# A change to a kernel

A Trainium2 kernel in Tile. Each change is traced through the code before it is run; then its result is given, and at the end why.

## The reference

~~~python
import jax, jax.numpy as jnp
from jax import lax
import numpy as np
D_MODEL = 1024
BATCH = 1
SEQ = 1024
DEPTH = 1
HEAD_DIM = 64
DIL_PAIRS = ((128, 1), (512, 4), (2048, 16))
N_DIL_GROUPS = len(DIL_PAIRS)
HEADS_PER_DIL_GROUP = 4
N_DIL_HEADS = N_DIL_GROUPS * HEADS_PER_DIL_GROUP
DIL_WIDTH = N_DIL_HEADS * HEAD_DIM
DIL_OUT_WIDTH = HEADS_PER_DIL_GROUP * HEAD_DIM
N_FOX_HEADS = 8
FOX_WIDTH = N_FOX_HEADS * HEAD_DIM
FOX_BLOCK = 128
N_BRANCHES = 2
D_FF = -(-8 * D_MODEL // (3 * 256)) * 256
RMS_EPS = 1e-6
NEG_INF = -1e30
ATTN_SCALE = HEAD_DIM ** -0.5
IN_COLS = 3 * DIL_WIDTH + 3 * FOX_WIDTH + N_FOX_HEADS + N_BRANCHES * D_MODEL
kernel_name = 'hybrid_dilated_fox_gated_block'
def rms_norm(x, g):
    xf = x.astype(jnp.float32)
    y = xf * lax.rsqrt(jnp.mean(xf * xf, axis=-1, keepdims=True) + RMS_EPS)
    return (y * g.astype(jnp.float32)).astype(x.dtype)
def alibi_slopes(n):
    return 2.0 ** (-8.0 * jnp.arange(1, n + 1, dtype=jnp.float32) / n)
def dilated_window_attention(q, k, v, window, dilation, slopes):
    b, s, h, dh = q.shape
    w = window // dilation
    span = w * dilation
    s_pad = -(-s // span) * span
    nb = s_pad // span
    pad = ((0, 0), (0, s_pad - s), (0, 0), (0, 0))
    def to_blocks(t):
        return jnp.pad(t, pad).reshape(b, nb, w, dilation, h, dh)
    def with_prev(t):
        prev = jnp.pad(t, ((0, 0), (1, 0), (0, 0), (0, 0), (0, 0), (0, 0)))[:, :-1]
        return jnp.concatenate([prev, t], axis=2)
    qb = to_blocks(q)
    kw = with_prev(to_blocks(k))
    vw = with_prev(to_blocks(v))
    scores = jnp.einsum('bnqrhd,bnkrhd->bnrhqk', qb, kw,
                        preferred_element_type=jnp.float32) * ATTN_SCALE
    qi = jnp.arange(w)[:, None]
    ki = jnp.arange(2 * w)[None, :] - w
    rel = qi - ki
    glob = jnp.arange(nb)[:, None] * w + ki
    valid = ((rel >= 0) & (rel <= w))[None] & (glob >= 0)[:, None, :]
    bias = -slopes[:, None, None] * (rel * dilation).astype(jnp.float32)[None]
    logits = jnp.where(valid[None, :, None, None], scores + bias[None, None, None], NEG_INF)
    m = jnp.max(logits, axis=-1, keepdims=True)
    p = jnp.exp(logits - m)
    denom = jnp.sum(p, axis=-1, keepdims=True)
    lse = (m + jnp.log(denom))[..., 0]
    o = jnp.einsum('bnrhqk,bnkrhd->bnqrhd', (p / denom).astype(v.dtype), vw,
                   preferred_element_type=jnp.float32)
    out = o.reshape(b, s_pad, h, dh)[:, :s]
    lse = lse.transpose(0, 1, 4, 2, 3).reshape(b, s_pad, h)[:, :s]
    return out, lse
def forgetting_attention(q, k, v, log_f):
    b, s, h, dh = q.shape
    c = jnp.cumsum(log_f, axis=1)
    s_pad = -(-s // FOX_BLOCK) * FOX_BLOCK
    nblk = s_pad // FOX_BLOCK
    qb = jnp.pad(q, ((0, 0), (0, s_pad - s), (0, 0), (0, 0)))
    qb = qb.reshape(b, nblk, FOX_BLOCK, h, dh).transpose(1, 0, 2, 3, 4)
    cqb = jnp.pad(c, ((0, 0), (0, s_pad - s), (0, 0)))
    cqb = cqb.reshape(b, nblk, FOX_BLOCK, h).transpose(1, 0, 3, 2)
    ck = c.transpose(0, 2, 1)
    starts = jnp.arange(nblk) * FOX_BLOCK
    kpos = jnp.arange(s)
    def block(args):
        q_blk, c_blk, start = args
        sc = jnp.einsum('bqhd,bkhd->bhqk', q_blk, k,
                        preferred_element_type=jnp.float32) * ATTN_SCALE
        decay = c_blk[..., None] - ck[:, :, None, :]
        qpos = start + jnp.arange(FOX_BLOCK)
        mask = kpos[None, :] <= qpos[:, None]
        p = jax.nn.softmax(jnp.where(mask, sc + decay, NEG_INF), axis=-1)
        return jnp.einsum('bhqk,bkhd->bqhd', p.astype(v.dtype), v,
                          preferred_element_type=jnp.float32)
    out = lax.map(block, (qb, cqb, starts))
    return out.transpose(1, 0, 2, 3, 4).reshape(b, s_pad, h, dh)[:, :s]
def setup_inputs(seed: int = 0) -> dict:
    key = jax.random.key(seed)
    ks = jax.random.split(key, 13)
    f32 = jnp.float32
    def dense(k, shape, fan_in, gain=1.0):
        return jax.random.normal(k, shape, f32) * (gain * fan_in ** -0.5)
    return {
        'x': jax.random.normal(ks[0], (BATCH, SEQ, D_MODEL), f32),
        'norm_mix_g': 1.0 + 0.01 * jax.random.normal(ks[1], (DEPTH, D_MODEL), f32),
        'w_in': dense(ks[2], (DEPTH, D_MODEL, IN_COLS), D_MODEL),
        'b_fgt': jax.random.uniform(ks[3], (DEPTH, N_FOX_HEADS), f32, 1.0, 4.0),
        'b_gate': 0.01 * jax.random.normal(ks[4], (DEPTH, N_BRANCHES * D_MODEL), f32),
        'w_dil_out': dense(ks[5], (DEPTH, DIL_OUT_WIDTH, D_MODEL), DIL_OUT_WIDTH),
        'w_fox_out': dense(ks[6], (DEPTH, FOX_WIDTH, D_MODEL), FOX_WIDTH),
        'w_out': dense(ks[7], (DEPTH, D_MODEL, D_MODEL), D_MODEL),
        'norm_ffn_g': 1.0 + 0.01 * jax.random.normal(ks[8], (DEPTH, D_MODEL), f32),
        'w_ffn_in': dense(ks[9], (DEPTH, D_MODEL, 2 * D_FF), D_MODEL),
        'w_ffn_down': dense(ks[10], (DEPTH, D_FF, D_MODEL), D_FF),
        'norm_final_g': 1.0 + 0.01 * jax.random.normal(ks[11], (D_MODEL,), f32),
    }
def reference(x, norm_mix_g, w_in, b_fgt, b_gate, w_dil_out, w_fox_out, w_out,
              norm_ffn_g, w_ffn_in, w_ffn_down, norm_final_g):
    b, s, _ = x.shape
    slopes = alibi_slopes(N_DIL_HEADS).reshape(N_DIL_GROUPS, HEADS_PER_DIL_GROUP)
    o1 = DIL_WIDTH
    o2 = 3 * DIL_WIDTH
    o3 = o2 + 3 * FOX_WIDTH
    o4 = o3 + N_FOX_HEADS
    for layer in range(DEPTH):
        h = rms_norm(x, norm_mix_g[layer])
        proj = h @ w_in[layer]
        dil = proj[..., :o2].reshape(b, s, 3, N_DIL_GROUPS, HEADS_PER_DIL_GROUP, HEAD_DIM)
        fox = proj[..., o2:o3].reshape(b, s, 3, N_FOX_HEADS, HEAD_DIM)
        f_logit = proj[..., o3:o4].astype(jnp.float32) + b_fgt[layer]
        gates = jax.nn.sigmoid(proj[..., o4:].astype(jnp.float32) + b_gate[layer])
        g_a, g_b = gates[..., :D_MODEL], gates[..., D_MODEL:]
        outs, lses = [], []
        for g, (window, dilation) in enumerate(DIL_PAIRS):
            o_g, lse_g = dilated_window_attention(dil[:, :, 0, g], dil[:, :, 1, g],
                                                  dil[:, :, 2, g], window, dilation, slopes[g])
            outs.append(o_g)
            lses.append(lse_g)
        alpha = jax.nn.softmax(jnp.stack(lses, axis=0), axis=0)
        o_a = jnp.sum(alpha[..., None] * jnp.stack(outs, axis=0), axis=0)
        y_a = o_a.reshape(b, s, DIL_OUT_WIDTH).astype(x.dtype) @ w_dil_out[layer]
        o_b = forgetting_attention(fox[:, :, 0], fox[:, :, 1], fox[:, :, 2],
                                   jax.nn.log_sigmoid(f_logit))
        y_b = o_b.reshape(b, s, FOX_WIDTH).astype(x.dtype) @ w_fox_out[layer]
        merged = (g_a * y_a + g_b * y_b).astype(x.dtype)
        x = x + merged @ w_out[layer]
        h2 = rms_norm(x, norm_ffn_g[layer])
        gu = h2 @ w_ffn_in[layer]
        x = x + (jax.nn.silu(gu[..., :D_FF]) * gu[..., D_FF:]) @ w_ffn_down[layer]
    return rms_norm(x, norm_final_g)
_drawn_inputs = setup_inputs
def setup_inputs(seed=0):
    import zlib
    import numpy as np
    out = dict(_drawn_inputs(seed))
    spreads = {}
    factors = {'norm_mix_g': 8.0, 'b_gate': 30.178, 'norm_ffn_g': 34.111, 'norm_final_g': 31.996}
    for name, (base, spread) in spreads.items():
        noise = np.random.default_rng([zlib.crc32(name.encode()), seed]).standard_normal(out[name].shape)
        drawn = base * np.exp(spread * noise) if base else spread * noise
        out[name] = __import__('jax').numpy.asarray(drawn.astype(out[name].dtype))
    for name, factor in factors.items():
        out[name] = (out[name] * factor).astype(out[name].dtype)
    return out
~~~

## The kernel

This version passes the check below. Parts that the changes do not touch are left out, as marked.

~~~python
from contextlib import ExitStack
import concourse.bass as bass
import concourse.tile as tile
from concourse import bass_isa, mybir
from concourse.masks import make_identity
from concourse._compat import with_exitstack
F32 = mybir.dt.float32
F32R = mybir.dt.float32r
I32 = mybir.dt.int32
AF = mybir.ActivationFunctionType
ALU = mybir.AluOpType
PSUM = bass.MemoryType.PSUM
P = 128
D = 1024
S = 1024
KT = D // P
NT = S // P
HALF = 512
DH = 64
SCALE = DH ** -0.5
EPS = 1e-6
DIL_W = 768
FOX_W = 512
# ... lines 24 to 26 left out
DFF = 2816
NFF = DFF // P
NEG = -1e30
BIG = 1e33
SLOPES = [2.0 ** (-8.0 * k / 12.0) for k in range(1, 13)]
class Pair:
    def __init__(self, hi, lo):
        self.hi, self.lo = hi, lo
    def __getitem__(self, idx):
        return Pair(self.hi[idx], self.lo[idx])
# ... lines 37 to 53 left out
):
# ... lines 55 to 57 left out
    def pool_of(name, bufs, side="left"):
        return tc.tile_pool(name=name, bufs=bufs, side=side, reuse_waits="tile")
    wpool = ctx.enter_context(tc.tile_pool(name="wpool", bufs=2))
    cpool = ctx.enter_context(tc.tile_pool(name="cpool", bufs=1))
    small = ctx.enter_context(tc.tile_pool(name="small", bufs=4))
    right = ctx.enter_context(tc.tile_pool(name="right", bufs=1, side="right")).tile([P, 88], F32, name="right")
# ... lines 64 to 66 left out
    psd = ctx.enter_context(tc.tile_pool(name="psd", bufs=6, space=PSUM))
    psf = ctx.enter_context(tc.tile_pool(name="psf", bufs=2, space=PSUM))
    dpool = ctx.enter_context(tc.tile_pool(name="dpool", bufs=1, space=bass.MemoryType.DRAM))
    o_dram = dpool.tile([6, P, S], F32, name="o_dram")
    uid = [0]
    def nm(s):
        uid[0] += 1
        return f"{s}_{uid[0]}"
    def pd():
        return psd.tile([P, HALF], F32, tag="d", name=nm("pd"))
    def split(hi, lo, src):
        nc.scalar.activation(out=hi, in_=src, func=AF.Copy)
        return nc.vector.tensor_tensor(out=lo, in0=src, in1=hi.bitcast(F32), op=ALU.subtract)
    def mm3(psum, w, m, start, stop):
        nc.tensor.matmul(psum, w.hi, m.hi, start=start, stop=False)
        nc.tensor.matmul(psum, w.hi, m.lo, start=False, stop=False)
        last_mm[0] = nc.tensor.matmul(psum, w.lo, m.hi, start=False, stop=stop)
    last_mm = [None]
    last_w = [None]
    def load_w(src, kt, n, tag="w", bufs=2, pool=None, chunk=None, rpool=None, rbufs=2, shared=0, between=None):
        pool = pool or wpool
        row = -(-n // P) * P
        hi = pool.tile([P, kt, row], F32R, tag=tag + "h", name=nm("wh"), bufs=bufs)
        lo = pool.tile([P, kt, row], F32R, tag=tag + "l", name=nm("wl"), bufs=bufs)
        chunk = chunk or n
        for c0 in range(0, n, chunk):
            cs = slice(c0, min(n, c0 + chunk))
            own = rpool and c0 >= shared
            raw = (rpool if own else wpool).tile([P, kt, cs.stop - c0], F32, tag="wr", name=nm("wr"),
# ... lines 96 to 102 left out
    ident = cpool.tile([P, P], F32, name="ident")
    make_identity(nc, ident[:])
    ones = cpool.tile([P, P], F32, name="ones")
    epst = cpool.tile([P, 1], F32, name="epst")
    nc.gpsimd.memset(epst[:], EPS)
    def load_gain(pool, g):
        t = pool.tile([P, D], F32, tag="gain", name=nm("gain"), bufs=1)
        nc.scalar.dma_start(out=t[:], in_=g.broadcast_to([P, D]))
        return t
    def rstd(ss, by_sqrt):
        def tiny(n):
            return small.tile([P, 1], F32, tag=n, name=nm(n))
# ... lines 115 to 130 left out
    def norm_transpose(xt, gain, hT, col, pool, by_sqrt, bufs=2):
        hn = pool.tile([P, D], F32, tag="hn", name=nm("hn"), bufs=bufs)
        ss = small.tile([P, 1], F32, tag="ss", name=nm("ss"))
# ... lines 134 to 137 left out
        for k0 in range(0, KT, 4):
            pt = psf.tile([P, HALF], F32, tag="f", name=nm("pt"))
# ... lines 140 to 142 left out
            p4 = pt[:].rearrange("p (k t) -> p k t", k=4)
            split(hT.hi[:, k0:k0 + 4, col:col + P], hT.lo[:, k0:k0 + 4, col:col + P], p4)
    def projT1(w, h2, evac, hh):
        pt = pd()
        for k in range(KT):
            mm3(pt[:], w[:, k], h2[hh][:, k], k == 0, k == KT - 1)
        evac(hh, pt)
    def projT(w, h2, evac, kt=KT):
        pt = [pd(), pd()]
        for k in range(kt):
            for hh in range(2):
                m = h2[hh][:, k]
                nc.tensor.matmul(pt[hh][:], w.hi[:, k], m.hi, start=(k == 0), stop=False)
                nc.tensor.matmul(pt[hh][:], w.hi[:, k], m.lo, start=False, stop=False)
            for hh in range(2):
                m = h2[hh][:, k]
                nc.tensor.matmul(pt[hh][:], w.lo[:, k], m.hi, start=False, stop=(k == kt - 1))
        for hh in range(2):
            evac(hh, pt[hh])
    hT_t = hpool.tile([P, 2, KT, S], F32R, name="hT_t")
    hT_all = Pair(hT_t[:, 0], hT_t[:, 1])
    hT = [hT_all[:, :, hh * HALF:(hh + 1) * HALF] for hh in range(2)]
    g_dram = dpool.tile([2 * KT, P, S], F32, name="g_dram")
    fqk_dram = dpool.tile([2, 4, 2, P, S], F32, name="fqk_dram")
    vf_dram = dpool.tile([NT, P, FOX_W], F32, name="vf_dram")
    dqk_dram = dpool.tile([2, 3, 2, P, S], F32, name="dqk_dram")
    vd_dram = dpool.tile([3, NT, P, 256], F32, name="vd_dram")
    STR = ((1, 4, 8), (1, 8, 8))
    def view(t, r):
        return t.rearrange("p (i r) -> p r i", r=r)
    def ahead(pool, c0, dst, dl=1, sc=1.0):
        pf = [psf.tile([P, HALF], F32, tag="f", name=nm("pf")) for _ in range(2)]
        w = load_w(w_in[:, c0:c0 + P], KT, P)
        for hh in range(2):
            for k in range(KT):
                mm3(pf[hh][:], w[:, k], hT[hh][:, k], k == 0, k == KT - 1)
        n = HALF // dl
        st = pool.tile([P, dl, S // dl], F32, tag="fst", name=nm("fst"), bufs=2)
        for hh in range(2):
            nc.scalar.activation(out=st[:, :, hh * n:(hh + 1) * n], in_=view(pf[hh][:], dl), func=AF.Copy, scale=sc)
        nc.scalar.dma_start(out=dst, in_=st[:].rearrange("p r i -> p (r i)"))
    def dil_cols(u, g, a):
        return a * DIL_W + g * 256 + u * P
    TWOS = [[(0, g, a) for g in range(2)] for a in range(2)]
    BESIDE = [(0, 2, 0), (0, 2, 1)] + [(1, g, a) for g in range(3) for a in range(2)]
    B11, B21 = hT[0][:, :4], hT[0][:, 4:]
    B12, B22 = hT[1][:, :4], hT[1][:, 4:]
    def raw_w(src):
        t = wpool.tile([P, KT, P], F32, tag="wr", name=nm("wr"), bufs=2)
        nc.sync.dma_start(out=t[:], in_=src.rearrange("(k p) c -> p k c", p=P))
        return t
    def pair_of(raw):
        w = Pair(*[wpool.tile([P, KT, P], F32R, tag="w" + n, name=nm("w" + n), bufs=2) for n in "hl"])
        split(w.hi[:], w.lo[:], raw)
        return w
    def left_side(pool, rg, ru, bufs):
        def pair(k, tag, bufs):
            return Pair(*[pool.tile([P, k, P], F32R, tag=tag + n, name=nm("w" + n), bufs=bufs) for n in "hl"])
        def fill(w, raw):
            split(w.hi[:], w.lo[:], raw)
            return w
        g1, g2, u1, u2 = rg[:, :4], rg[:, 4:], ru[:, :4], ru[:, 4:]
        S34, A22, A1 = pair(KT, "s34", 1), pair(4, "a22", bufs), pair_of(rg[:])
        s12 = pool.tile([P, KT, P], F32, tag="s", name=nm("s12"), bufs=2)
# ... lines 207 to 209 left out
        s34 = pool.tile([P, KT, P], F32, tag="s", name=nm("s34"), bufs=2)
        nc.gpsimd.tensor_tensor(out=s34[:, :4], in0=g1, in1=u1, op=ALU.subtract)
        nc.gpsimd.tensor_tensor(out=s34[:, 4:], in0=g2, in1=s12[:, 4:], op=ALU.subtract)
        return A1, S12, fill(S34, s34[:]), fill(A22, u2)
    def prod(bank, a, b, first=False):
        for k in range(4):
            w, m = a[:, k], b[:, k]
            for n, (p, q) in enumerate(((w.hi, m.hi), (w.hi, m.lo), (w.lo, m.hi))):
                last_mm[0] = nc.tensor.matmul(bank[:], p, q, start=first and k == 0 and n == 0,
                                              stop=k == 3 and n == 2, skip_group_check=True)
    def projections(pool, T, c, dst, dls, sc, hl=False):
        T1, T2, T3, T4 = T
        o1, o2 = [pool.tile([P, dl, S // dl], F32, tag="qo", name=nm("qo"), bufs=3) for dl in dls]
        n1, n2 = [HALF // dl for dl in dls]
        cc, v2, v3 = [pool.tile([P, HALF], F32, tag=n, name=nm(n), bufs=1) for n in ("cc", "v2", "v3")]
        A1, S12, S34, A22 = left_side(pool, *[raw_w(w_in[:, c0:c0 + P]) for c0 in c], 1)
        b1, b2, b3 = pd(), pd(), pd()
        def copy(out, bank, r=1):
            nc.scalar.activation(out=out, in_=view(bank[:], r), func=AF.Copy, scale=sc)
        def join(out, bank, other, r=1):
            p, q = view(bank[:], r), view(other[:], r)
            if sc == 1.0:
                nc.vector.tensor_tensor(out=out, in0=p, in1=q, op=ALU.add)
            else:
                nc.vector.scalar_tensor_tensor(out=out, in0=p, scalar=sc, in1=q, op0=ALU.mult, op1=ALU.add)
# ... lines 235 to 249 left out
        for o, d in zip((o2, o1), dst[::-1]):
            flat = o[:].rearrange("p r i -> p (r i)")
            if hl:
                hi = pool.tile([P, S], F32R, tag="qh", name=nm("qh"), bufs=1)
# ... lines 254 to 258 left out
    LAG = 3
# ... lines 260 to 263 left out
    def finish(pool, po, den, o):
        dn = pool.tile([P, HALF], F32, tag="den", name=nm("den"), bufs=1)
        rn = pool.tile([P, HALF], F32, tag="rc", name=nm("rc"), bufs=1)
        nc.scalar.activation(out=rn[:], in_=den[:], func=AF.Ln)
        nc.scalar.activation(out=rn[:], in_=rn[:], func=AF.Exp, scale=-1.0)
        nc.vector.tensor_tensor(out=dn[:], in0=den[:], in1=rn[:], op=ALU.mult)
        nc.vector.scalar_tensor_tensor(out=dn[:], in0=dn[:], scalar=2.0, in1=rn[:],
                                       op0=ALU.subtract, op1=ALU.mult)
        nc.vector.scalar_tensor_tensor(out=o, in0=po[:], scalar=-1.0, in1=dn[:],
                                       op0=ALU.mult, op1=ALU.mult)
    def turns(ops):
        done = []
        for two in zip(*ops[::-1]):
            for o, a, b in two:
                def mm():
                    return nc.tensor.matmul(o, a, b, start=True, stop=True)
                if len(done) < 2:
                    done.append(mm())
                else:
                    with tc.issue_after(done[0].ins), tc.issue_after(done[1].ins):
                        mm()
    lf = cpool.tile([P, NT, 8], F32, name="lf")
    negc = cpool.tile([P, NT, 8], F32, name="negc")
    w0_ctx = pool_of("w0", 1, side="right")
    w0pool = w0_ctx.__enter__()
    def load_wv(w, cols):
        for c0, n, at in cols:
            raw = wpool.tile([P, KT, n], F32, tag="wr" if n == P else "wf", name=nm("wr"), bufs=2 if n == P else 1)
            nc.sync.dma_start(out=raw[:], in_=w_in[:, c0:c0 + n].rearrange("(k p) c -> p k c", p=P))
            last = split(w.hi[:, :, at:at + n], w.lo[:, :, at:at + n], raw[:])
        return last
    with pool_of("foxv", 2) as vpool:
        xts = []
        def load_x():
            i = len(xts)
            if i < NT:
                xts.append(vpool.tile([P, D], F32, tag="xt", name=nm("xt"), bufs=4))
                nc.sync.dma_start(out=xts[i][:], in_=x[i * P:(i + 1) * P, :])
# ... lines 302 to 304 left out
        bg = cpool.tile([P, 16], F32, name="bg")
        bf = cpool.tile([P, 8], F32, name="bf")
# ... lines 307 to 312 left out
        def values(i):
            hh, c = divmod(i * P, HALF)
            st = vpool.tile([P, FOX_W], F32, tag="vst", name=nm("vst"), bufs=2)
            n = 256 if i < 2 else FOX_W
            for c0 in range(0, FOX_W, n):
                pv = pd()
                for k in range(KT):
                    mm3(pv[:, :n], hT[hh][:, k, c:c + P], wv[:, k, c0:c0 + n], k == 0, k == KT - 1)
                nc.vector.tensor_copy(st[:, c0:c0 + n], pv[:, :n])
            nc.gpsimd.dma_start(out=vf_dram[i], in_=st[:])
        for i in range(NT):
# ... lines 324 to 326 left out
            if i == NT - 3:
                w0 = Pair(*[w0pool.tile([P, KT, 264], F32R, name=nm("w0"), bufs=1) for _ in range(2)])
# ... lines 329 to 332 left out
    with pool_of("comb1", 1) as tpool:
        hl = tpool.tile([P, 2, 4, 4, HALF], F32R, name="tT1")
        T1, T2, T3, T4 = T = [Pair(hl[:, 0, i], hl[:, 1, i]) for i in range(4)]
        def form(k0):
            ks = slice(k0, k0 + 2)
            f1, f2, f3, f4 = [wpool.tile([P, 2, HALF], F32, tag=t, name=nm("f"), bufs=2)
                              for t in ("wh", "wh", "wl", "wl")]
            def vec(out, p, q, op=ALU.subtract):
                nc.vector.tensor_tensor(out=out[:], in0=p[:], in1=q[:], op=op)
            def back(out, b):
                vec(out, b.hi[:, ks].bitcast(F32), b.lo[:, ks].bitcast(F32), ALU.add)
            def keep(t, f):
                split(t.hi[:, ks], t.lo[:, ks], f[:])
# ... lines 346 to 357 left out
        with pool_of("dilv", 1) as vpool:
            sts = [vpool.tile([P, 512], F32, name=nm("vst"), bufs=1) for _ in range(2)]
            w12 = Pair(*[vpool.tile([P, KT, 512], F32R, name=nm("wv"), bufs=1) for _ in range(2)])
# ... lines 361 to 408 left out
        with pool_of("proj", 1) as upool:
            cums = [upool.tile([P] + d, F32, name=n, bufs=1) for n, d in (
                ("sums", [2, P]), ("az", [NT * 8]), ("u", [NT * 8]), ("t1", [NT * 8]), ("tot", [NT, 8]))]
            for pr in range(0, 4, 2):
                for a in range(2):
                    c0 = FOX0 + a * FOX_W + pr * P
                    projections(upool, T, (c0, c0 + P), [fqk_dram[a, pr + i] for i in range(2)], (1, 1),
                                (SCALE, 1.0)[a], True)
                if pr == 0:
                    decay(*cums)
            for two in TWOS:
                projections(upool, T, [dil_cols(*t) for t in two], [dqk_dram[t] for t in two],
                            [STR[a][g] for u, g, a in two], (SCALE, 1.0)[two[0][2]])
    f_ctx = pool_of("beside", 1)
    fpool = f_ctx.__enter__()
    R0 = fpool.tile([P, 256], F32, name="R0", bufs=1)
    R1 = fpool.tile([P, 2, 256], F32, name="R1", bufs=1)
    R2 = fpool.tile([P, P], F32, name="R2", bufs=1)
    with pool_of("dilm", 1) as mpool:
        ri = mpool.tile([P, 256], I32, name="ri", bufs=1)
        nc.gpsimd.iota(out=ri[:], pattern=[[1, 256]], base=0, channel_multiplier=-1)
        nc.vector.tensor_copy(R0[:], ri[:])
        nc.vector.tensor_scalar(out=R2[:], in0=R0[:, :P], scalar1=8.0, scalar2=None, op0=ALU.mult)
        nc.gpsimd.affine_select(out=R0[:], in_=R0[:], compare_op=ALU.is_ge, fill=BIG, base=0,
                                pattern=[[1, 256]], channel_multiplier=-1)
# ... lines 434 to 437 left out
        odd = mpool.tile([P, P], I32, name="odd", bufs=1)
        oddf = mpool.tile([P, P], F32, name="oddf", bufs=1)
        nc.vector.tensor_scalar(out=odd[:], in0=ri[:, :P], scalar1=1, scalar2=None, op0=ALU.bitwise_and)
        nc.vector.tensor_copy(oddf[:], odd[:])
        nc.vector.scalar_tensor_tensor(out=R2[:], in0=oddf[:], scalar=BIG, in1=R2[:],
                                       op0=ALU.mult, op1=ALU.add)
        r1 = mpool.tile([P, 2, 256], I32, name="r1", bufs=1)
        nc.gpsimd.iota(out=r1[:], pattern=[[-1, 2], [1, 256]], base=0, channel_multiplier=-2)
        nc.vector.tensor_copy(R1[:], r1[:])
        nc.gpsimd.affine_select(out=R1[:], in_=R1[:], compare_op=ALU.is_ge, fill=BIG, base=0,
                                pattern=[[-1, 2], [1, 256]], channel_multiplier=-2)
        nc.gpsimd.affine_select(out=R1[:], in_=R1[:], compare_op=ALU.is_ge, fill=BIG, base=P,
                                pattern=[[1, 2], [-1, 256]], channel_multiplier=2)
    with pool_of("fox", 1) as spool:
        vf = spool.tile([P, NT, 4, 2, DH], F32, name="vf", bufs=1)
        nc.gpsimd.dma_start(out=vf[:].rearrange("p t a b d -> p t (a b d)"), in_=vf_dram.rearrange("t p c -> p t c"))
        def fox_qk(pool, ql, pr):
            qx = [pool.tile([P, S], F32R, tag=f"qx{e}", name=nm("qx"), bufs=1) for e in range(2)]
            kx = [pool.tile([P, S], F32R, tag=f"kx{e}", name=nm("kx"), bufs=1) for e in range(2)]
            for e in range(2):
                q, k = [fqk_dram[a, pr, :, half[e], :] for a in range(2)]
                for to, src in ((kx, k), (qx, (q[0], q[0]))):
                    for i in range(2):
                        nc.scalar.dma_start(out=to[e][half[i], :].bitcast(F32), in_=src[i])
                nc.scalar.dma_start(out=ql[e][:DH, :].bitcast(F32), in_=q[1])
            return qx, ql, kx
        def fox_scores(pool, qk, h, b):
            qx, ql, kx = qk
            e = h % 2
            nj = 4 * b + 4
            width = [HALF - P * max(0, j - 4 * b) for j in range(nj)]
            off = [sum(width[:j]) for j in range(nj + 1)]
            L = pool.tile([P, off[nj]], F32, tag=f"L{b}", name=nm("L"), bufs=2)
            Mx = pool.tile([P, HALF], F32, tag="Mx", name=nm("Mx"), bufs=4)
            for j in range(nj):
                n = max(width[j], 256)
                qs = slice((b + 1) * HALF - n, (b + 1) * HALF)
                pt = pd()
                kj = kx[e][:, j * P:(j + 1) * P]
                nc.tensor.matmul(pt[:, HALF - n:], kj, qx[e][:, qs], start=True, stop=False)
                nc.tensor.matmul(pt[:, HALF - n:], kj, ql[e][:, qs], start=False, stop=True)
                Lj = L[:, off[j]:off[j + 1]]
                c0 = HALF - width[j]
                nc.scalar.activation(out=Lj, in_=pt[:, c0:], func=AF.Identity,
                                     bias=negc[:, j, h:h + 1])
                if j >= 4 * b:
                    nc.gpsimd.affine_select(out=Lj[:, :P], in_=Lj[:, :P], compare_op=ALU.is_ge,
                                            fill=NEG, base=0, pattern=[[1, P]], channel_multiplier=-1)
                if j == 0:
                    if b == 0:
                        nc.vector.tensor_copy(Mx[:, :P], Lj[:, :P])
                else:
                    prev = L[:, c0:HALF] if j == 1 else Mx[:, c0:]
                    nc.vector.tensor_tensor(out=Mx[:, c0:], in0=prev, in1=Lj, op=ALU.max)
            nc.gpsimd.partition_all_reduce(Mx[:], Mx[:], P, bass_isa.ReduceOp.max)
            return L, Mx, width, off
        def fox_exp(sc, b):
            L, Mx, width, off = sc
            nj = 4 * b + 4
            runs = [(j, j + 2) for j in range(0, 4 * b, 2)] + [(j, j + 1) for j in range(4 * b, nj)]
            for j0, j1 in runs:
# ... lines 499 to 501 left out
                if n == 1:
                    nc.vector.tensor_tensor(out=Lr, in0=Lr, in1=Mx[:, c0:], op=ALU.subtract)
                else:
                    L3 = Lr.rearrange("p (a c) -> p a c", a=n)
                    nc.vector.tensor_tensor(out=L3, in0=L3,
                                            in1=Mx[:].unsqueeze(1).broadcast_to([P, n, HALF]),
                                            op=ALU.subtract)
                nc.scalar.activation(out=Lr, in_=Lr, func=AF.Exp)
            for j in range(1, nj):
                c0 = HALF - width[j]
                if j == 1 and c0:
                    nc.vector.tensor_copy(Mx[:, :c0], L[:, :c0])
                prev = L[:, c0:HALF] if j == 1 else Mx[:, c0:]
                nc.vector.tensor_tensor(out=Mx[:, c0:], in0=prev, in1=L[:, off[j]:off[j + 1]], op=ALU.add)
        def fox_values(pool, scs, pr, b):
            nj = 4 * b + 4
            for sc in scs:
                fox_exp(sc, b)
            po, den = pd(), pd()
            for j in range(nj - 1, -1, -1):
                for e in (1, 0):
                    L, _, width, off = scs[e]
                    nc.tensor.matmul(po[half[e], HALF - width[j]:], vf[:, j, pr, e], L[:, off[j]:off[j + 1]],
                                     start=(j == nj - 1), stop=(j == 0), skip_group_check=True)
            for e in (1, 0):
                nc.tensor.matmul(den[half[e], :], ones[:, :64], scs[e][1][:], start=True, stop=True)
            o = pool.tile([P, HALF], F32, tag="o", name=nm("o"), bufs=2)
            finish(pool, po, den, o[:])
            nc.gpsimd.dma_start(out=o_dram[2 + pr, :, b * HALF:(b + 1) * HALF], in_=o[:])
        with pool_of("foxa", 2) as apool:
            pend = None
            ql = [apool.tile([P, S], F32R, name=f"ql{e}", bufs=1) for e in range(2)]
            for e in range(2):
                nc.gpsimd.memset(ql[e][DH:, :].bitcast(F32), 0.0)
            for pr in range(4):
                qk = fox_qk(apool, ql, pr)
                for b in range(2):
                    unit = [fox_scores(apool, qk, 2 * pr + e, b) for e in range(2)], pr, b
                    if pend:
                        fox_values(apool, *pend)
                    pend = unit
            fox_values(apool, *pend)
    for u, g, a in BESIDE:
        ahead(fpool, dil_cols(u, g, a), dqk_dram[u, g, a], STR[a][g], (SCALE, 1.0)[a])
    with pool_of("dil", 1) as spool:
        vd, last_pv = [None, None, None], [None]
        def load_vd(pool, g):
            vd[g] = pool.tile([P, NT, 2, 2, DH], F32, tag=f"vd{g}", name=nm("vd"), bufs=1)
            nc.gpsimd.dma_start(out=vd[g][:].rearrange("p t a b d -> p t (a b d)"),
                                in_=vd_dram[g].rearrange("t p c -> p t c"))
        load_vd(spool, 0)
        load_vd(spool, 1)
        def dil_qk(pool, u):
            qk = [[None, None] for _ in range(3)]
            for g in range(3):
                for a in range(2):
                    qk[g][a] = pool.tile([P, STR[a][g], S // STR[a][g]], F32, tag=f"qk{g}{a}", name=nm("dqk"), bufs=1)
                    nc.scalar.dma_start(out=qk[g][a][:].rearrange("p r i -> p (r i)"), in_=dqk_dram[u, g, a])
            return qk
        def dil_scores(pool, qk, u, b):
            L0, L2, Mx, L1 = [[pool.tile([P] + d, F32, tag=n, name=nm(n), bufs=bufs) for e in range(2)]
                              for n, d, bufs in (("L0", [NT, P], 3), ("L2", [4, P], 3),
                                                 ("Mx", [HALF], 4), ("L1", [2, 2, 256], 3))]
            def rows(g, a, e):
                return qk[g][a][half[e]]
            for jj in range(2):
                pts = [pd(), pd()]
                ms = [P if j < NT - 1 else 64 for j in range(4 * jj, 4 * jj + 4)]
                turns([[(pts[e][:, i * P:i * P + m], rows(0, 1, e)[:, 0, j * P:(j + 1) * P],
                         rows(0, 0, e)[:, 0, j * P + b:j * P + 2 * m:2])
                        for i, (j, m) in enumerate(zip(range(4 * jj, NT), ms))] for e in range(2)])
                for e in range(2):
                    for a, m, w in ((0, 4, P),) if jj == 0 else ((0, 3, P), (3, 1, 64)):
                        nc.vector.scalar_tensor_tensor(
                            out=L0[e][:, 4 * jj + a:4 * jj + a + m, :w], scalar=-SLOPES[2 * u + e],
                            in0=R0[:, b:2 * w:2].unsqueeze(1).broadcast_to([P, m, w]),
                            in1=pts[e][:, a * P:a * P + m * w].rearrange("p (a c) -> p a c", a=m),
                            op0=ALU.mult, op1=ALU.add)
            pts = [pd(), pd()]
            turns([[(pts[e][:, i * P:(i + 1) * P], rows(2, 1, e)[:, b + 2 * i], rows(2, 0, e)[:, b + 2 * i])
                    for i in range(4)] for e in range(2)])
            for e in range(2):
                nc.vector.scalar_tensor_tensor(
                    out=L2[e][:], in0=R2[:].unsqueeze(1).broadcast_to([P, 4, P]), scalar=-SLOPES[8 + 2 * u + e],
                    in1=pts[e][:].rearrange("p (a c) -> p a c", a=4), op0=ALU.mult, op1=ALU.add)
            for r2 in range(2):
                r = b + 2 * r2
                pts = [pd(), pd()]
                turns([[(pts[e][:, kb * 256:kb * 256 + 256], rows(1, 1, e)[:, r + 4 * kb], rows(1, 0, e)[:, r])
                        for kb in range(2)] for e in range(2)])
                for e in range(2):
                    nc.vector.scalar_tensor_tensor(
                        out=L1[e][:, r2], in0=R1[:], scalar=-4.0 * SLOPES[4 + 2 * u + e],
                        in1=pts[e][:].rearrange("p (k i) -> p k i", k=2), op0=ALU.mult, op1=ALU.add)
            scs = list(zip(L0, L1, L2, Mx))
            for sc in scs:
                over_keys(sc, ALU.max)
                nc.gpsimd.partition_all_reduce(sc[3][:], sc[3][:], P, bass_isa.ReduceOp.max)
            return scs
        def by_query(Mx):
            return (Mx[:].rearrange("p (a c) -> p a c", a=NT), Mx[:].rearrange("p (i r) -> p r i", r=2),
                    Mx[:].rearrange("p (m c) -> p c m", c=4))
        def over_keys(sc, op):
            L0, L1, L2, Mx = sc
            M0, M1, M2 = by_query(Mx)
            nc.vector.tensor_copy(M0[:, 0], L0[:, 0, :64])
            nc.vector.tensor_tensor(out=M0[:, 1:], in0=L0[:, 1:, :64], in1=L0[:, :NT - 1, 64:], op=op)
            nc.vector.tensor_tensor(out=M2, in0=M2, in1=L2[:], op=op)
            for kb in range(2):
                nc.vector.tensor_tensor(out=M1, in0=M1, in1=L1[:, :, kb], op=op)
        def dil_exp(sc):
            L0, L1, L2, Mx = sc
            M0, M1, M2 = by_query(Mx)
            nc.vector.tensor_tensor(out=L0[:, :, :64], in0=L0[:, :, :64], in1=M0, op=ALU.subtract)
            nc.vector.tensor_tensor(out=L0[:, :NT - 1, 64:], in0=L0[:, :NT - 1, 64:], in1=M0[:, 1:],
                                    op=ALU.subtract)
            nc.scalar.activation(out=L0[:, :NT - 1], in_=L0[:, :NT - 1], func=AF.Exp)
            nc.scalar.activation(out=L0[:, NT - 1, :64], in_=L0[:, NT - 1, :64], func=AF.Exp)
            nc.vector.tensor_tensor(out=L2[:], in0=L2[:], in1=M2, op=ALU.subtract)
            nc.scalar.activation(out=L2[:], in_=L2[:], func=AF.Exp)
            for kb in range(2):
                nc.vector.tensor_tensor(out=L1[:, :, kb], in0=L1[:, :, kb], in1=M1, op=ALU.subtract)
            nc.scalar.activation(out=L1[:], in_=L1[:], func=AF.Exp)
            over_keys(sc, ALU.add)
        def dil_values(pool, scs, u, b, o):
            for sc in scs:
                dil_exp(sc)
            po, den = pd(), pd()
            todo = []
            for e in (1, 0):
                L0, L1, L2, _ = scs[e]
                p0, p1, p2 = po[half[e], :], *[po[half[e], :].rearrange(*v, **n) for *v, n in (
                    ("p (i r) -> p r i", dict(r=2)), ("p (m c) -> p c m", dict(c=4)))]
                one = [(p1[:, r2], 1, b + 2 * r2 + 4 * kb, L1[:, r2, kb]) for r2 in range(2) for kb in range(2)]
                one += [(p2[:, c2], 2, b + 2 * c2, L2[:, c2]) for c2 in range(4)]
                for j in range(NT):
                    m = P if j < NT - 1 else 64
                    one.append((p0[:, j * 64:j * 64 + m], 0, j, L0[:, j, :m]))
                todo.append(one)
            n = len(todo[0])
            for i in range(n):
                for e, one in zip((1, 0), todo):
                    dst, g, tt, src = one[i]
                    last_pv[0] = nc.tensor.matmul(dst, vd[g][:, tt, u, e], src, start=(i == 0), stop=(i == n - 1),
                                                  skip_group_check=True)
            for e in (1, 0):
                nc.tensor.matmul(den[half[e], :], ones[:, :64], scs[e][3][:], start=True, stop=True)
            finish(pool, po, den, o[:, b::2])
            if b == 1:
                nc.gpsimd.dma_start(out=o_dram[u], in_=o[:])
        with pool_of("dila", 1) as apool:
            pend = None
            for u in range(2):
                qk = dil_qk(apool, u)
                for b in range(2):
                    scs = dil_scores(apool, qk, u, b)
                    if b == 0:
                        o = apool.tile([P, S], F32, tag="o", name=nm("o"), bufs=1)
                    if not pend:
                        load_vd(apool, 2)
                    unit = scs, u, b, o
                    if pend:
                        dil_values(apool, *pend)
                    pend = unit
            dil_values(apool, *pend)
    for i, (br, dt) in enumerate(merge_order):
        n = br * KT + dt
        with tc.issue_after(last_pv[0].ins) if i == 2 * KT - 1 else ExitStack():
            ahead(fpool, GATE0 + n * P, g_dram[n])
    f_ctx.__exit__(None, None, None)
    with pool_of("gates", 2) as mpool:
        def land():
            return mpool.tile([P, S], F32, tag="land", name=nm("land"), bufs=4)
        ohl = {}
        def load_o(br, c0, n):
            o = Pair(mpool.tile([P, n, S], F32R, name=nm("oh"), bufs=1),
                     mpool.tile([P, n, S], F32R, name=nm("ol"), bufs=1))
            for c in range(n):
                raw = land()
                nc.gpsimd.dma_start(out=raw[:], in_=o_dram[c0 + c])
                split(o.hi[:, c], o.lo[:, c], raw[:])
            ohl[br] = o
        def merge(br, dt):
            gt = land()
            nc.sync.dma_start(out=gt[:], in_=g_dram[br * KT + dt])
            nc.scalar.activation(out=gt[:], in_=gt[:], func=AF.Sigmoid,
                                 bias=bg[:, br * 8 + dt:br * 8 + dt + 1])
            if br == 1:
                ms[dt] = mpool.tile([P, S], F32, tag="m", name=nm("m"), bufs=LAG + 2)
            def evac(hh, pt):
                hs = slice(hh * HALF, (hh + 1) * HALF)
                m, g = ms[dt][:, hs], gt[:, hs]
                if br == 1:
                    nc.vector.tensor_tensor(out=m, in0=pt[:], in1=g, op=ALU.mult)
                else:
                    nc.vector.tensor_tensor(out=g, in0=pt[:], in1=g, op=ALU.mult)
                    nc.vector.tensor_tensor(out=m, in0=m, in1=g, op=ALU.add)
                    split(hT[hh].hi[:, dt], hT[hh].lo[:, dt], m)
            wsrc, kt = ((w_dil_out, 2), (w_fox_out, 4))[br]
            w = load_w(wsrc[:, dt * P:(dt + 1) * P], kt, P)
            projT(w, [ohl[br][:, :, hh * HALF:(hh + 1) * HALF] for hh in range(2)], evac, kt)
        load_o(1, 2, 4)
        ms = {}
        for n, (br, dt) in enumerate(merge_order):
            merge(br, dt)
            if n == 0:
                load_o(0, 0, 2)
    x1_dram = dpool.tile([NT, P, D], F32, name="x1_dram")
    x_ctx = pool_of("xpool", 1, side="right")
    x1 = x_ctx.__enter__().tile([P, NT, D], F32, name="x1")
    with pool_of("wout", 2) as mpool:
        gain2 = load_gain(mpool, norm_ffn_g)
        for c0 in range(0, D, HALF):
# ... lines 715 to 717 left out
                def mms(t, k):
                    mm3(pts[t][:], hT[hh][:, k, t * P:(t + 1) * P], ws[k // 2][:, k % 2], k == 0, k == KT - 1)
                def take(t):
                    xs = x1[:, 4 * hh + t, c0:c0 + HALF]
                    nc.vector.tensor_tensor(out=xs, in0=pts[t][:], in1=xs, op=ALU.add)
                    if c0 > 0:
                        nc.scalar.dma_start(out=x1_dram[4 * hh + t], in_=x1[:, 4 * hh + t, :])
                        norm_transpose(x1[:, 4 * hh + t, :], gain2, hT[hh], t * P, mpool, True, 4)
# ... lines 726 to 745 left out
    a_dram = dpool.tile([NFF, P, S], F32, name="a_dram")
    t_ctx = pool_of("comb", 1)
    tT = t_ctx.__enter__().tile([P, 2, 3, 4, HALF], F32R, name="tT")
    T2, T3, T4 = [Pair(tT[:, 0, i], tT[:, 1, i]) for i in range(3)]
    T1 = B12
    def from_bank(out, bank, other, op=ALU.add):
        nc.vector.tensor_tensor(out=out, in0=bank[:], in1=other[:], op=op)
    PLAIN = 2
    k_ctx = pool_of("keep", 1, side="right")
    f1 = k_ctx.__enter__().tile([P, 4, HALF], F32, name="f1")
    with pool_of("first", 2) as fpool:
        def plain(j):
            sg = [fpool.tile([P, HALF], F32, tag="sg", name=nm("sg")) for _ in range(2)]
            a = fpool.tile([P, S], F32, tag="a", name=nm("a"))
            def evac_g(hh, pt):
                nc.scalar.activation(out=sg[hh][:], in_=pt[:], func=AF.Sigmoid)
                nc.vector.tensor_tensor(out=sg[hh][:], in0=pt[:], in1=sg[hh][:], op=ALU.mult)
            def evac_u(hh, pt):
                nc.vector.tensor_tensor(out=a[:, hh * HALF:(hh + 1) * HALF], in0=pt[:], in1=sg[hh][:],
                                        op=ALU.mult)
# ... lines 766 to 774 left out
        f2, f3, f4 = [fpool.tile([P, 4, HALF], F32, name=nm("f"), bufs=1) for _ in range(3)]
        def vec(out, p, q, op=ALU.subtract):
            nc.vector.tensor_tensor(out=out[:], in0=p[:], in1=q[:], op=op)
        def back(out, b):
            vec(out, b.hi.bitcast(F32), b.lo.bitcast(F32), ALU.add)
# ... lines 780 to 794 left out
    with pool_of("up", 1) as fpool:
        def tmp(n):
            return fpool.tile([P, HALF], F32, tag=n, name=nm(n), bufs=1)
        def up(j):
            A1, S12, S34, A22 = left_side(fpool, *[raw_w(w_ffn_in[:, c:c + P]) for c in (j * P, DFF + j * P)], 2)
            b1, b2, b3 = pd(), pd(), pd()
            a = fpool.tile([P, S], F32, tag="a", name=nm("a"), bufs=2)
# ... lines 802 to 832 left out
    with pool_of("down", 1) as fpool:
        acc = fpool.tile([P, NT, D], F32, name="acc", bufs=1)
        for gi, grp in enumerate(groups):
# ... lines 836 to 844 left out
            for t in range(NT):
                sq = [None, None]
                if last:
                    xf = fpool.tile([P, D], F32, tag="xf", name=nm("xf"), bufs=3)
                if gi == 3:
                    xr = fpool.tile([P, D], F32, tag="xf", name=nm("xr"), bufs=3)
                    nc.gpsimd.dma_start(out=xr[:], in_=x1_dram[t])
                for ch in range(2):
# ... lines 853 to 861 left out
                    if last:
                        sq[ch] = small.tile([P, 1], F32, tag="sq", name=nm("sq"))
# ... lines 864 to 867 left out
                if last:
                    ss = small.tile([P, 1], F32, tag="ss", name=nm("ss"))
# ... lines 870 to 880 left out
_INS = ['x', 'norm_mix_g', 'w_in', 'b_fgt', 'b_gate', 'w_dil_out', 'w_fox_out', 'w_out',
        'norm_ffn_g', 'w_ffn_in', 'w_ffn_down', 'norm_final_g']
_OUTS = [((1, 1024, 1024), 'float32')]
def kernel(**inputs):
# ... lines 885 to 891 left out
    for name in _INS:
        a = _np.ascontiguousarray(inputs[name])
        arrays[f"in_{name}_dram"] = a
        args.append(nc.dram_tensor(f"in_{name}_dram", a.shape, _mybir.dt.from_np(a.dtype), kind="ExternalInput").ap())
    for i, (shape, dtype) in enumerate(_OUTS):
        dt = _mybir.dt.from_np(_np.dtype(dtype))
        args.append(nc.dram_tensor(f"out_{i}_dram", shape, dt, kind="ExternalOutput").ap())
# ... lines 899 to 904 left out
~~~

## The check

Each version is built for the chip and then run in the instruction-level simulator with its race detector on. The run must end, and the outputs must be finite and agree with the reference within bounds. A version can fail by a data race, a semaphore race, a deadlock, NaN or inf, wrong values, a read of memory that it has not written, or a refusal by the build. The simulator fills memory that was never written with NaN and refuses most reads of bytes that still belong to an earlier tile. Tile gives a tile its slot at its first write; tiles of one tag take their slots in the order in which the code first writes them, while other ready work may be reordered; a deadlock over slots is found when the kernel is built. The race detector takes semaphore waits and drains, with what follows from them, as order. Queue order serves between TensorE's matmuls and transposes, except in the row-tile case below; on another engine it does not order a compute instruction's write after an earlier compute instruction's read, whatever the distance. It also counts as data races, when nothing orders them, two engines on one PSUM bank and 32-partition quadrant, reads included; two matmuls from different row tiles of one tiling mode into one bank and quadrant; and two Pool instructions in which different Q7 cores both read or both write the same 16 partitions, the cores being counted from each operand's start partition. A wait on an engine's compute instruction covers its earlier compute instructions. Most reads of SBUF or PSUM bytes last written under another tensor's name are refused, padding included.

## Change 1, to the kernel above

~~~diff
--- before.py
+++ after.py
@@ -448,8 +448,8 @@
                                 pattern=[[-1, 2], [1, 256]], channel_multiplier=-2)
         nc.gpsimd.affine_select(out=R1[:], in_=R1[:], compare_op=ALU.is_ge, fill=BIG, base=P,
                                 pattern=[[1, 2], [-1, 256]], channel_multiplier=2)
-    with pool_of("fox", 1) as spool:
-        vf = spool.tile([P, NT, 4, 2, DH], F32, name="vf", bufs=1)
+    with pool_of("attention", 1) as apool:
+        vf = apool.tile([P, NT, 4, 2, DH], F32, tag="v", name="vf", bufs=1)
         nc.gpsimd.dma_start(out=vf[:].rearrange("p t a b d -> p t (a b d)"), in_=vf_dram.rearrange("t p c -> p t c"))
         def fox_qk(pool, ql, pr):
             qx = [pool.tile([P, S], F32R, tag=f"qx{e}", name=nm("qx"), bufs=1) for e in range(2)]
@@ -528,40 +528,34 @@
             o = pool.tile([P, HALF], F32, tag="o", name=nm("o"), bufs=2)
             finish(pool, po, den, o[:])
             nc.gpsimd.dma_start(out=o_dram[2 + pr, :, b * HALF:(b + 1) * HALF], in_=o[:])
-        with pool_of("foxa", 2) as apool:
-            pend = None
-            ql = [apool.tile([P, S], F32R, name=f"ql{e}", bufs=1) for e in range(2)]
-            for e in range(2):
-                nc.gpsimd.memset(ql[e][DH:, :].bitcast(F32), 0.0)
-            for pr in range(4):
-                qk = fox_qk(apool, ql, pr)
-                for b in range(2):
-                    unit = [fox_scores(apool, qk, 2 * pr + e, b) for e in range(2)], pr, b
-                    if pend:
-                        fox_values(apool, *pend)
-                    pend = unit
-            fox_values(apool, *pend)
-    for u, g, a in BESIDE:
-        ahead(fpool, dil_cols(u, g, a), dqk_dram[u, g, a], STR[a][g], (SCALE, 1.0)[a])
-    with pool_of("dil", 1) as spool:
+        pend = None
+        ql = [apool.tile([P, S], F32R, tag=f"ql{e}", name=f"ql{e}", bufs=1) for e in range(2)]
+        for e in range(2):
+            nc.gpsimd.memset(ql[e][DH:, :].bitcast(F32), 0.0)
+        for pr in range(4):
+            qk = fox_qk(apool, ql, pr)
+            for b in range(2):
+                unit = [fox_scores(apool, qk, 2 * pr + e, b) for e in range(2)], pr, b
+                if pend:
+                    fox_values(apool, *pend)
+                pend = unit
+        for u, g, a in BESIDE:
+            ahead(fpool, dil_cols(u, g, a), dqk_dram[u, g, a], STR[a][g], (SCALE, 1.0)[a])
         vd, last_pv = [None, None, None], [None]
-        def load_vd(pool, g):
-            vd[g] = pool.tile([P, NT, 2, 2, DH], F32, tag=f"vd{g}", name=nm("vd"), bufs=1)
-            nc.gpsimd.dma_start(out=vd[g][:].rearrange("p t a b d -> p t (a b d)"),
+        def load_vd(g):
+            nc.gpsimd.dma_start(out=vd[g].rearrange("p t a b d -> p t (a b d)"),
                                 in_=vd_dram[g].rearrange("t p c -> p t c"))
-        load_vd(spool, 0)
-        load_vd(spool, 1)
         def dil_qk(pool, u):
             qk = [[None, None] for _ in range(3)]
             for g in range(3):
                 for a in range(2):
-                    qk[g][a] = pool.tile([P, STR[a][g], S // STR[a][g]], F32, tag=f"qk{g}{a}", name=nm("dqk"), bufs=1)
+                    qk[g][a] = pool.tile([P, STR[a][g], S // STR[a][g]], F32, tag=f"{'q' if g else 'k'}{'l' if g > 1 else 'x'}{a}",
+                                         name=nm("dqk"), bufs=1)
                     nc.scalar.dma_start(out=qk[g][a][:].rearrange("p r i -> p (r i)"), in_=dqk_dram[u, g, a])
             return qk
         def dil_scores(pool, qk, u, b):
-            L0, L2, Mx, L1 = [[pool.tile([P] + d, F32, tag=n, name=nm(n), bufs=bufs) for e in range(2)]
-                              for n, d, bufs in (("L0", [NT, P], 3), ("L2", [4, P], 3),
-                                                 ("Mx", [HALF], 4), ("L1", [2, 2, 256], 3))]
+            L0, L2, L1 = [[slot(n) for e in range(2)] for n in ("L0", "L2", "L1")]
+            Mx = [pool.tile([P, HALF], F32, tag="Mx", name=nm("Mx"), bufs=4) for e in range(2)]
             def rows(g, a, e):
                 return qk[g][a][half[e]]
             for jj in range(2):
@@ -649,21 +643,36 @@
             finish(pool, po, den, o[:, b::2])
             if b == 1:
                 nc.gpsimd.dma_start(out=o_dram[u], in_=o[:])
-        with pool_of("dila", 1) as apool:
-            pend = None
-            for u in range(2):
-                qk = dil_qk(apool, u)
-                for b in range(2):
-                    scs = dil_scores(apool, qk, u, b)
-                    if b == 0:
-                        o = apool.tile([P, S], F32, tag="o", name=nm("o"), bufs=1)
-                    if not pend:
-                        load_vd(apool, 2)
-                    unit = scs, u, b, o
-                    if pend:
-                        dil_values(apool, *pend)
-                    pend = unit
-            dil_values(apool, *pend)
+        dims = dict(L0=[NT, P], L2=[4, P], L1=[2, 2, 256])
+        ring = {n: [apool.tile([P] + d, F32, tag=n if n == "L0" else "d" + n, name=nm(n), bufs=2)
+                    for _ in range(2)] for n, d in dims.items()}
+        turn = dict.fromkeys(ring, 0)
+        def slot(n):
+            turn[n] += 1
+            return ring[n][(turn[n] - 1) % 3]
+        def over(n):
+            return apool.tile([P, n], F32, tag="L1", name=nm("over"), bufs=2)
+        for u in range(2):
+            qk = dil_qk(apool, u)
+            for b in range(2):
+                scs = dil_scores(apool, qk, u, b)
+                if u == b == 0:
+                    fox_values(apool, *pend)
+                    pend = None
+                    vd01 = apool.tile([P, 2, NT, 2, 2, DH], F32, tag="v", name="vd01", bufs=1)
+                    ov1, ov2 = over(3 * S), over(3 * S - HALF)
+                    vd[:] = vd01[:, 0], vd01[:, 1], ov1[:, :2 * S].rearrange("p (t a b d) -> p t a b d", t=NT, a=2, b=2)
+                    for g in range(3):
+                        load_vd(g)
+                    for n, t in (("L0", ov1[:, 2 * S:]), ("L1", ov2[:, S:2 * S]), ("L2", ov2[:, 2 * S:])):
+                        d = dims[n]
+                        ring[n].append(t.rearrange("p (a b c) -> p a b c", a=2, b=2) if len(d) == 3 else
+                                       t.rearrange("p (a b) -> p a b", a=d[0]))
+                    o = ov2[:, :S]
+                if pend:
+                    dil_values(apool, *pend)
+                pend = scs, u, b, o
+        dil_values(apool, *pend)
     for i, (br, dt) in enumerate(merge_order):
         n = br * KT + dt
         with tc.issue_after(last_pv[0].ins) if i == 2 * KT - 1 else ExitStack():
~~~

### Trace

1. The diff, hunk by hunk.
 - Pools "fox" and "foxa" become one pool "attention", and `vf` gets tag "v".
 - The Fox loop is dedented. The last `fox_values` call moves later, and the BESIDE projections now come before it.
 - `load_vd` fills slices instead of its own tiles.
 - `dil_qk` reuses the tags kx, qx and ql.
 - `dil_scores` takes L0, L2 and L1 from `slot(n)` instead of fresh pool tiles.
 - Pools "dil" and "dila" go. `ring` holds two tiles for each of L0, L2, L1, and a third is cut from `ov1`/`ov2` (tag "L1"). `vd01` takes tag "v", and `o` is a slice of `ov2`.

2. Shapes of the carved tiles. `ov1` has 3072 floats: `vd[2]` takes 2048 (8·2·2·64) and the third L0 takes 1024 (8·128). `ov2` has 2560: `o` takes 1024, the third L1 1024 (2·2·256), the third L2 512 (4·128). The Fox tile of tag "L1" is `off[8]` = 4·512+512+384+256+128 = 3328 floats, so both fit in its slot. Tag "L0" is `off[4]` = 1280 floats, and the ring tile needs 1024. The slices are disjoint.

3. Does the space fit? The printed tags of "attention" are: v 16384, six of kx/qx/ql 24576, L0 10240, L1 26624, Mx 8192, o 4096, den and rc 4096, dL2 4096, dL1 8192, which makes 106496 bytes. hT_t is 65536. wpool's wh, wl and wr, at 4 KiB tiles and two buffers each, are 24576. "beside" is 1024+2048+512+8192 = 11776. The printed cpool tiles are about 1.6 KiB. That is about 210000 against roughly 208 KiB (212992) usable, by the Trainium skill's SBUF page. It is tight; the remaining small tiles and wpool's "wf" depend partly on lines left out. The printed sum is under the limit.

4. Can slots deadlock at the handover? The first dilated unit writes `ring["L0"]`, which needs the Fox L0 tiles of pr=3, b=0. Their reader `fox_values` was issued during pr=3, b=1, so they can be released. The tags kx, qx and ql are last read in `fox_scores` of pr=3, b=1, which precedes `dil_qk`. Mx has four buffers: two for the pending Fox unit and two for the first dilated unit. "v" and "L1" are first rewritten by `load_vd` and later, after `fox_values(apool, *pend)` at u=b=0. None of these requests waits on something that needs the request itself.

5. Who writes the new names before they are read? `dqk_dram` for BESIDE is written by `ahead` before `dil_qk(apool, 0)` is issued. `vd[0..2]` are loaded by three DMAs before the first `dil_values`. In L0 the columns `[NT-1, 64:]` stay unwritten, and `dil_exp` reads `L0[:, :NT - 1]` and `L0[:, NT - 1, :64]` only, so that region is not touched. All carved operands are SBUF with unit innermost step, and the DMA targets are whole partition rows.

6. Now the ring by hand: `turn[n] += 1; return ring[n][(turn[n] - 1) % 3]`, two calls per unit for each of L0, L2, L1.
 - Unit (0,0): turn 1, 2, so e=0 gets index 0 and e=1 gets index 1. The ring has two members then, so both exist.
 - The third member is appended after that call.
 - Unit (0,1): turn 3, 4, so e=0 gets index 2 and e=1 gets index 0.
 - Unit (1,0): indices 1, 2. Unit (1,1): indices 0, 1.

7. Question: is index 0 finished with when unit (0,1) takes it? The loop runs `scs = dil_scores(apool, qk, u, b)` first and `dil_values(apool, *pend)` after. At u=0, b=1 the pending unit is (0,0), whose e=0 head lives in index 0 and whose `dil_exp` has not been issued.
 The `scalar_tensor_tensor` with `out=L0[e][:, ...]`, e=1, writes index 0 before it in program order; L2 and L1 do the same.
 Before the change these were distinct tiles of a tag with `bufs=3`: the fourth tile's first write had to wait for release of an earlier one, so the old values were read first.
 A ring member is one tile, so the dependency tracker sees two ordinary writes, then the reads. Those reads return the later write. The dependency is honoured, so this is no race; the order itself is wrong.

8. The same happens later. Unit (1,0) takes indices 1, 2 while (0,1) is pending on 2, 0, so index 2 is lost. Unit (1,1) takes 0, 1 while (1,0) is pending on 1, 2, so index 1 is lost. Each collision is on every schedule.

9. What values follow? In `dil_values` of (0,0), e=0 subtracts its own Mx from the scores of head e=1, odd queries. Mx is a maximum of other logits, so the difference is not bounded by 0.
 With `norm_mix_g` scaled by 8, q and k have spread about 8, and logits about 8·8·8·(1/8) = 64. Per-query maxima of different heads and queries then differ by tens, so `exp` yields values up to e^30 and beyond, some past the fp32 limit near e^88.

10. The overwritten tile is then used a second time. `dil_exp` works in place, so index 0 now holds exponentials v. When (0,1) becomes pending and is evaluated, its e=1 head computes exp(v − Mx) on them. With Mx up to a few hundred, any v above about 300 to 400, that is any difference above about 6 in step 9, overflows to inf. With differences of tens over 512 queries this is practically certain.
 Inf enters `den` through `over_keys(sc, ALU.add)`. Then `finish` takes Ln(inf), Exp(−inf)=0, and `den·rn` = inf·0 = NaN.

11. Remaining places. `o = ov2[:, :S]` is now one buffer made once and written by `finish` for b=0 and b=1 of each u. The write for u=1, b=0 is issued after the DMA of u=0, so it is ordered behind that read by the tracked access. `last_pv` is set by the final `dil_values` before the gates use it.

12. Weighing: space and slots show no printed fault. The ring overwrite is certain on every schedule and does not depend on unseen lines. Plain wrong values are what a mild data range would give. With these logits an exponential of an exponential should overflow first, so the forecast is inf followed by NaN.

Verdict before the run: it produces NaN or inf (chance of passing: 3 in 100).

### Result

The version produced NaN or inf.

~~~text
NonfiniteError: dt.float32@L0_499_3682_set:[[1024, 128], [1, 896]]_acted has 1 nonfinite elements, 0.0008719308035714285%
~~~

## Trying a fix

Steps 7 and 8 found it. The message's [[1024, 128], [1, 896]] is `dil_exp`'s Exp over `L0[:, :NT - 1]` of a ring tile with rows of 1024, not one cut from `ov1`; one of 114688 results overflowed. Pending units must be read before their members are rewritten, as space forbids four.

~~~diff
--- before.py
+++ after.py
@@ -656,4 +656,6 @@
             qk = dil_qk(apool, u)
             for b in range(2):
+                if u or b:
+                    dil_values(apool, *pend)
                 scs = dil_scores(apool, qk, u, b)
                 if u == b == 0:
@@ -670,6 +672,4 @@
                                        t.rearrange("p (a b) -> p a b", a=d[0]))
                     o = ov2[:, :S]
-                if pend:
-                    dil_values(apool, *pend)
                 pend = scs, u, b, o
         dil_values(apool, *pend)
~~~

Every reader of L0, L1 and L2 now stands before the next `slot` write, so the tracker orders that write after the reads. Fox still finishes behind the first dilated scores. No space is added, and Mx needs at most four tiles. The new order of bank requests looks free of a slot cycle. What remains is a race or a wrong value in the carved tiles that the overflow hid, which seems unlikely. Chance of passing: 88 in 100.

The patched version passed the check.

The run confirms the cure; the patched version was not run on a chip. The check passes because the pending unit is read before its members are rewritten. It gives up issuing the next dilated unit's scores first. With that order two members per name would do, so the third could go. "space forbids four" is a guess: it leans on left-out lines.

## Why change 1 failed

The deciding rule comes from the code: a ring member is a single tile, so tracked dependencies follow program order and put the later write before the reads. Before the change the tag gave each unit its own tiles, and the slot's release held the fourth back. That the overflow arose in unit (0,0) is likely. A chip would execute the same ordered overwrite and compute wrong data (not run).

The trace in hindsight. Steps 6 and 7 decided it: the index count 0,1 / 2,0 / 1,2 / 0,1 recounts correctly, and so does the scores-before-values order.

Step 5 is false in "All carved operands are SBUF with unit innermost step": `finish(pool, po, den, o[:, b::2])` writes the carved `o` with step 2. Its "the DMA targets are whole partition rows" is false as well: `load_vd` fills half of each row of `vd01`, and 2048 of the 3072 floats of each row of `ov1`.

Step 12 is likely false in "an exponential of an exponential should overflow first": a single nonfinite element fits the plain difference of step 9, reached at the first Exp, before `den` and `finish`.

The failing version was built and simulated, which settles the space and slot doubts of steps 3 and 4 for it. The patched version's pass does the same for the new order. Step 3 rested partly on left-out lines, and step 9's magnitudes were an estimate.

To carry over. When per-unit pool tiles become a hand-rotated ring of fixed tiles in a loop that issues the next unit's scores before the pending unit's values, count the members both units hold. Two units of two heads need four, or every pending read of a member must stand in the code before its next write, because Tile orders an overwrite after the reads that precede it in the code, but not after reads that the code issues later.
